# A change to a kernel

A Trainium2 kernel in raw Bass. Each change is traced through the code before it is run; then its result is given, and at the end why.

## The inputs

From the reference program:

~~~python
D_MODEL = 1024
BATCH = 1
SEQ = 1024
DEPTH = 1
DEC_BATCH = 8
DEC_SEQ = 4
PAST_LEN = 1024
PAGE_SIZE = 128
HEAD_DIM = 64
NSA_HEADS = 8
NSA_GROUPS = 2
NSA_HPG = NSA_HEADS // NSA_GROUPS
RET_HEADS = 4
RET_DK = 64
RET_DV = 64
MEM_HEADS = 4
N_MEM = 256
CMP_BLK = 32
CMP_STRIDE = 16
CMP_HID = 256
SLC_BLK = 64
N_SEL = 16
WINDOW = 512
Q_BLK = 128
RET_CHUNK = 128
N_EXPERTS = 32
TOP_K = 4
D_FF = 1024
SWIGLU_LIMIT = 7.0
SWIGLU_ALPHA = 1.702
MOE_BLK = 128
EPS = 1e-6
NEG = -1e30
BIG = 1e9
ROPE_BASE = 10000.0
SLC_RATIO = SLC_BLK // CMP_STRIDE
CMP_OVL = CMP_BLK // CMP_STRIDE - 1
NSA_Q_COLS = NSA_HEADS * HEAD_DIM
NSA_KV_COLS = 2 * NSA_GROUPS * HEAD_DIM
NSA_GATE_COLS = 3 * NSA_HEADS
RET_QK_COLS = RET_HEADS * RET_DK
RET_V_COLS = RET_HEADS * RET_DV
MEM_Q_COLS = MEM_HEADS * HEAD_DIM
SPLIT_SIZES = (NSA_Q_COLS, NSA_KV_COLS, NSA_KV_COLS, NSA_KV_COLS, NSA_GATE_COLS,
               RET_QK_COLS, RET_QK_COLS, RET_V_COLS, RET_V_COLS, MEM_Q_COLS)
~~~

The reference program's inputs, by name, type and shape:

~~~text
x_prompt: float32 [1, 1024, 1024]
x_sample: float32 [8, 4, 1024]
mem_prompt: float32 [1, 256, 1024]
cache_cmp_kv: float32 [1, 80, 128, 2, 2, 64]
cache_slc_kv: float32 [1, 80, 128, 2, 2, 64]
cache_win_kv: float32 [1, 8, 512, 2, 2, 64]
state_ret: float32 [1, 8, 4, 64, 64]
cache_mem_kv: float32 [1, 8, 256, 2, 4, 64]
page_table: int32 [8, 8]
norm1_g: float32 [1, 1024]
w_in: float32 [1, 1024, 2584]
q_norm_g: float32 [1, 64]
k_norm_cmp_g: float32 [1, 64]
k_norm_slc_g: float32 [1, 64]
k_norm_win_g: float32 [1, 64]
cmp_pe_k: float32 [1, 32, 64]
cmp_w1_k: float32 [1, 2048, 256]
cmp_w2_k: float32 [1, 256, 64]
cmp_pe_v: float32 [1, 32, 64]
cmp_w1_v: float32 [1, 2048, 256]
cmp_w2_v: float32 [1, 256, 64]
ret_norm_g: float32 [1, 64]
mem_norm_g: float32 [1, 1024]
w_mem_kv: float32 [1, 1024, 512]
mem_q_norm_g: float32 [1, 64]
mem_k_norm_g: float32 [1, 64]
w_out: float32 [1, 1024, 1024]
norm2_g: float32 [1, 1024]
w_router: float32 [1, 1024, 32]
b_router: float32 [1, 32]
w_up: float32 [1, 32, 1024, 2048]
b_up: float32 [1, 32, 2048]
w_down: float32 [1, 32, 1024, 1024]
b_down: float32 [1, 32, 1024]
~~~

## The kernel

This version passes the check below. Parts that the changes do not touch are left out, as marked.

~~~python
import concourse.bass as bass
from concourse import mybir
from contextlib import ExitStack
ALU = mybir.AluOpType
ACT = mybir.ActivationFunctionType
AX = mybir.AxisListType
F32 = mybir.dt.float32
BF16 = mybir.dt.bfloat16
I32 = mybir.dt.int32
P = 128
D = 1024
KC = D // P
S = 1024
PT = S // P
DB, QS = 8, 4
SR = DB * QS
T = S + SR
NT = PT + 1
HD = 64
# ... lines 20 to 23 left out
CQ, CKC, CKS, CKW, CGT, CRQ, CRK, CRV, CRG, CMQ = 0, 512, 768, 1024, 1280, 1304, 1560, 1816, 2072, 2328
# ... lines 25 to 32 left out
NE, TOPK, FF = 32, 4, 1024
ALPHA, LIMIT = 1.702, 7.0
CAP = 176
# ... lines 36 to 40 left out
NG = -(-CAP // 32)
# ... lines 42 to 87 left out
    ds = np.zeros((P, 4, SR))
# ... lines 89 to 112 left out
    at, packed = {}, []
# ... lines 114 to 153 left out
def phase_project(nc, k):
    i, o, at, C = k.i, k.o, k.at, k.C
    NA = NT + MT
    REST = (IN - 2048) // 4
    SL = [(0, 512), (512, 512), (1024, 512), (1536, 512), (2048, 368), (2416, 168)]
# ... lines 159 to 161 left out
    with ExitStack() as ctx:
        sb = lambda n, s, d=F32: ctx.enter_context(nc.sbuf_tensor(n, s, d))
        ps = lambda n, s, d=F32: ctx.enter_context(nc.psum_tensor(n, s, d))
        sem = k.sem
# ... lines 166 to 196 left out
        s_sT, s_sTm, s_o, s_R = sem("ret_scores"), sem("ret_scores_masked"), sem("ret_out"), sem("ret_state_updated")
# ... lines 198 to 209 left out
        def _(sp):
# ... lines 211 to 215 left out
            def load_w(n):
                c0, cn = SL[n]
# ... lines 218 to 274 left out
            for j in range(2):
                last = NA - 1 if (NA - 1) % 2 == j else NA - 2
# ... lines 277 to 299 left out
        def _(pe):
# ... lines 301 to 332 left out
            def project_sample():
# ... lines 334 to 344 left out
                for c in range(KC):
                    for n in range(4):
                        c0 = 2048 + REST * n
# ... lines 348 to 413 left out
        def _(act):
# ... lines 415 to 441 left out
            def evict_sample():
# ... lines 443 to 453 left out
                for n in range(4):
                    c0 = 2048 + REST * n
# ... lines 456 to 510 left out
        def _(dve):
            n_dc = [0]
            def link(ins):
                n_dc[0] += 1
                ins.then_inc(s_dc, 1)
                dve.wait_ge(s_dc, n_dc[0])
# ... lines 517 to 529 left out
            def norm(t):
# ... lines 531 to 559 left out
                src = zz[:R, CRQ:CRQ + 512].rearrange("p (h x) -> p h x", x=32)
# ... lines 561 to 600 left out
def phase_compress(nc, k):
    i, o, at, C, B = k.i, k.o, k.at, k.C, k.B
# ... lines 603 to 605 left out
    with ExitStack() as ctx:
        sb = lambda n, s, d=F32: ctx.enter_context(nc.sbuf_tensor(n, s, d))
        ps = lambda n, s, d=F32: ctx.enter_context(nc.psum_tensor(n, s, d))
        sem = k.sem
# ... lines 610 to 636 left out
        s_t, s_te = sem("pairs_transposed"), [sem("pairs_evicted_dve"), sem("pairs_evicted_act")]
# ... lines 638 to 645 left out
        s_sg, s_rms, s_rrt, s_st, s_out, s_gt = (sem("silu_sigmoid"), sem("ret_mean_square"), sem("ret_root"), sem("state_updated"),
# ... lines 647 to 836 left out
        def _(dve):
            n_dc = [0]
            def link(ins):
                n_dc[0] += 1
                ins.then_inc(s_dc, 1)
                dve.wait_ge(s_dc, n_dc[0])
            parts = ((P, slice(0, PT), 0, 4 * PT), (SR, slice(PT, NT), 4 * PT, 4 * NT))
            def sample_operands():
# ... lines 845 to 849 left out
                for h in range(4):
                    last = nc.vector.tensor_tensor(vz[:, h], k.rvs[:, h * 64:h * 64 + 64].unsqueeze(1).broadcast_to([SR, DB, HD]),
# ... lines 852 to 868 left out
            def sample_state():
                dve.wait_ge(s_ro, 1)
                for a in range(2):
                    last = nc.vector.tensor_copy(k.oret[:SR, PT, :].rearrange("p (i a e) -> p a i e", i=2, a=2)[:, a], ret_o[a][:])
                last.then_inc(s_rc, 1)
                dve.wait_ge(s_rd, 1)
                for m in range(2):
                    f = st[:, m].rearrange("p b e -> p (b e)")
                    last = nc.vector.scalar_tensor_tensor(out=f, in0=f, scalar=C[:, at["decay"]][:, 2 + m:3 + m], in1=ret_d[m][:],
# ... lines 878 to 885 left out
            def gates():
                dve.wait_ge(s_sg, 2)
                dve.wait_ge(s_s, 16 * 3)
                for R, ts, a, b in parts:
                    hv = lambda x: x[:R, ts].rearrange("p t (h d) -> p (t h) d", d=64)
                    link(nc.vector.tensor_tensor(k.rg[:R, ts], k.rg[:R, ts], silu[:R, ts], ALU.mult))
                    last = nc.vector.tensor_tensor(hv(k.rg), hv(k.rg), gain[:R].unsqueeze(1).broadcast_to([R, b - a, HD]), ALU.mult)
# ... lines 893 to 934 left out
def phase_prompt(nc, k):
    i, o, at, C, B = k.i, k.o, k.at, k.C, k.B
    wide = lambda x: UNITS[x][1] >= 4 and UNITS[x][0] in ("L", "W")
    win = lambda qt: list(range(max(0, qt - 4), qt + 1))
    UNITS = []
# ... lines 940 to 965 left out
    NPT, LAG = 4, 2
# ... lines 967 to 971 left out
    with ExitStack() as ctx:
        sb = lambda n, s, d=F32: ctx.enter_context(nc.sbuf_tensor(n, s, d))
        ps = lambda n, s, d=F32: ctx.enter_context(nc.psum_tensor(n, s, d))
        sem = k.sem
# ... lines 976 to 979 left out
        spare = [t[:].rearrange("p t x -> p (t x)") for t in (k.rg, k.oret, k.rT)]
# ... lines 981 to 989 left out
        s_sc, s_nm, s_ex, s_p = sem("scores_done"), sem("neg_max_ready"), sem("exp_done"), sem("p_scaled")
        s_t, s_te = sem("p_transposed"), sem("pT_evicted")
        s_rt, s_re = sem("ret_transposed"), sem("ret_evicted")
        s_pv, s_o = sem("value_step_done"), sem("attn_out_copied")
# ... lines 994 to 1017 left out
        def _(pe):
            ident = C[:, at["ident"]]
            def scores(x):
# ... lines 1021 to 1031 left out
                elif kind == "M":
                    for h in range(4):
                        b = 64 * (h % 2)
                        c0 = 512 * (h % 2) + 256 * (h // 2)
# ... lines 1036 to 1063 left out
            def turn(y):
# ... lines 1065 to 1076 left out
                else:
                    p = pbuf(qt, c)
                    for n, (j, kt) in enumerate(part):
                        for g in range(G):
                            c0 = base(kind) + j * P
                            mm = nc.tensor.transpose(out[:, (2 * n + g) * P:(2 * n + g + 1) * P], p[:, g, c0:c0 + P], ident)
                mm.then_inc(s_t, 1)
            def values(y):
# ... lines 1085 to 1087 left out
                src = PTs[y % NPT]
# ... lines 1089 to 1131 left out
        def _(act):
            def exponentials(x):
# ... lines 1134 to 1141 left out
                if kind == "M":
                    if qt:
                        act.wait_ge(s_t, last_step[("M", qt - 1, 0)] + 1)
                    for h in range(4):
                        c0 = 512 * (h % 2) + 256 * (h // 2)
# ... lines 1147 to 1154 left out
                for g in range(G):
                    if wide(x) and g:
                        act.wait_ge(s_nm, ex_by[x])
                    src = sc[g][:, 0:w] if wide(x) else t[:, 512 * g:512 * g + w]
# ... lines 1159 to 1162 left out
            def evict(y):
                x, part = STEPS[y]
                kind = UNITS[x][0]
                w = NCMP if kind == "C" else P
                n = 512 if kind in ("C", "M") else 2 * P * len(part)
                act.wait_ge(s_t, y + 1)
                if y >= NPT:
                    act.wait_ge(s_pv, y - NPT + 1)
                nc.scalar.copy(PTs[y % NPT][:w, 0:n], ptp[y % 2][:w, 0:n]).then_inc(s_te, 1)
            for t in range(NT):
                act.wait_ge(s_rt, t + 1)
                src = op[t % 2][:, 0:2 * P].rearrange("p (m x) -> p m x", m=2)[:, :, :rows(t)]
# ... lines 1175 to 1185 left out
        def _(dve):
            n_dc = [0]
            def link(ins):
                n_dc[0] += 1
                ins.then_inc(s_dc, 1)
                dve.wait_ge(s_dc, n_dc[0])
# ... lines 1192 to 1237 left out
            def output(n):
# ... lines 1239 to 1243 left out
                else:
                    dve.wait_ge(s_pv, last_q[qt] + 1)
                    nc.vector.tensor_copy(k.mixT[:, 0:4, q], op[qt % 2][:].rearrange("p (c x) -> p c x", c=HPG)).then_inc(s_o, 1)
# ... lines 1247 to 1271 left out
def load_caches(eng, k, pool):
    for b in range(DB // 2):
        for pg in range(PAGES):
# ... lines 1275 to 1278 left out
            src = k.i["cache_slc_kv"][0, bass.ds(page, 1)].rearrange("o t k g d -> (o t) (k g d)")
            eng.dma_start(k.nat[:, b, pg, :], src).then_inc(k.s_cache_pool if pool else k.s_cache, 16)
        if not pool:
            w = k.i["cache_win_kv"][0, b].rearrange("(m p) k g d -> p m (k g d)", p=P)
            eng.dma_start(k.natw[:, b], w).then_inc(k.s_cache, 16)
def load_w_out(sp, k, half):
    wv = k.i["w_out"][0]
    c0 = slice(half * 512, half * 512 + 512)
    for c in range(4):
        for g in range(G):
            r0 = (4 * g + c) * HD
            sp.dma_start(k.w_out[half][64 * g:64 * g + 64, c, :], wv[r0:r0 + HD, c0]).then_inc(k.s_w_out[half], 16)
    sp.dma_start(k.w_out[half][:, 4:8, :], wv[512:1024, c0].rearrange("(c p) n -> p c n", p=P)).then_inc(k.s_w_out[half], 16)
def phase_sample(nc, k):
    i, o, at, C, B = k.i, k.o, k.at, k.C, k.B
    NB = DB // 2
    SL, NS, WN, NW, CM = 0, 1024, 1056, 1568, 1600
# ... lines 1296 to 1298 left out
    with ExitStack() as ctx:
        sb = lambda n, s, d=F32: ctx.enter_context(nc.sbuf_tensor(n, s, d))
        ps = lambda n, s, d=F32: ctx.enter_context(nc.psum_tensor(n, s, d))
        sem = k.sem
        nat, natw = k.nat, k.natw
# ... lines 1304 to 1317 left out
        gr, gm = sb("gate_rows", [P, 2, 3]), sb("gate_all", [P, 24])
# ... lines 1319 to 1322 left out
        s_t, s_te = sem("cache_transposed"), [sem("cacheT_evicted_dve"), sem("cacheT_evicted_act")]
# ... lines 1324 to 1329 left out
        def load_half(eng, c0, pages, semaphore):
            for b in range(NB):
                for pg in pages:
                    n = (NB + b) * PAGES + pg
                    page = eng.value_load(k.pages[0:1, n:n + 1], min_val=0, max_val=i["cache_slc_kv"].shape[1] - 1)
                    src = i["cache_slc_kv"][0, bass.ds(page, 1)].rearrange("o t k g d -> (o t) (k g d)")
                    eng.dma_start(nat[:, b, pg, c0:c0 + P], src[:, c0:c0 + P]).then_inc(semaphore[b], 16)
        def load_window_half(eng, c0, semaphore):
            for b in range(NB):
                w = i["cache_win_kv"][0, NB + b].rearrange("(m p) k g d -> p m (k g d)", p=P)
                eng.dma_start(natw[:, b, :, c0:c0 + P], w[:, :, c0:c0 + P]).then_inc(semaphore[b], 16)
# ... lines 1341 to 1365 left out
        def _(pe):
            ident = C[:, at["ident"]]
            four = range(4)
            def turn(ch):
# ... lines 1370 to 1375 left out
                for u in four:
# ... lines 1377 to 1380 left out
                    if n >= 3:
                        for e in range(2):
                            pe.wait_ge(s_te[e], evicted(n - 2, e))
                    for m in four:
                        if st == 2:
                            src = nat_m[2 * u + j][:, m % 2, (m // 2) * P:(m // 2 + 1) * P]
                        else:
                            src = nat[:, u, 4 * j + m, 0:P] if j < 2 else natw[:, u, m, 0:P]
                        mm = nc.tensor.transpose(tp[n % 3][:, m, :], src, ident)
                    mm.then_inc(s_t, 1)
            def score(ch):
                st, j = CHUNKS[ch]
                for e in range(2):
                    pe.wait_ge(s_te[e], evicted(4 * ch + 4, e))
# ... lines 1395 to 1416 left out
            def turn_p(st):
                pe.wait_ge(s_p, st + 1)
                for j in range(3):
                    c0 = (SL, SL + 512, WN)[j]
# ... lines 1421 to 1462 left out
            for e in range(2):
                pe.wait_ge(s_te[e], evicted(20, e))
# ... lines 1465 to 1493 left out
            for e in range(2):
                pe.wait_ge(s_te[e], evicted(32, e))
# ... lines 1496 to 1498 left out
        def evict_keys(eng, copy, ch, e):
            for u in range(4):
# ... lines 1501 to 1503 left out
                eng.wait_ge(s_t, n + 1)
                if ch >= 2:
                    eng.wait_ge(s_kb, ch - 1)
                copy(kT[:, ch % 2, u, :], tp[n % 3][:].rearrange("p a b -> p (a b)")).then_inc(s_te[e], 1)
        @block.scalar
        def _(act):
            def exponential(out, src, bias, total, n):
                act.wait_ge(s_nm, n)
                nc.scalar.activation(out, src, ACT.Exp, bias=bias, accum_out=total).then_inc(s_ex, 1)
# ... lines 1513 to 1532 left out
        def _(dve):
            n_dc = [0]
            def link(ins):
                n_dc[0] += 1
                ins.then_inc(s_dc, 1)
                dve.wait_ge(s_dc, n_dc[0])
# ... lines 1539 to 1585 left out
            def mix(st):
                dve.wait_ge(s_ot, 1 if st == 0 else 3)
                for g in range(G):
                    h = slice(64 * g, 64 * g + 64)
                    src = sW[h, 0:P].rearrange("p (b y c q) -> p b y c q", b=NB, y=2, q=QS)[:, :, g]
                    dst = k.mixT[h, 0:4, S + 16 * st:S + 16 * st + 16].rearrange("p c (b q) -> p b c q", q=QS)
                    last = nc.vector.tensor_copy(dst, src)
                last.then_inc(s_mix, 1)
# ... lines 1594 to 1596 left out
            for st in range(2):
                for g in range(G):
                    h = slice(64 * g, 64 * g + 64)
                    src = k.qT[h, :, S + 16 * st:S + 16 * st + 16].rearrange("p c (b q) -> p b c q", q=QS)
                    dst = Qf[h, st, :].rearrange("p (b y c q) -> p b y c q", b=NB, y=2, q=QS)[:, :, g]
                    nc.vector.tensor_copy(dst, src)
            for a in range(2):
                h = slice(64 * a, 64 * a + 64)
                for m in range(2):
                    for y in range(2):
                        dst = Qm_all[h].rearrange("p (x y m r) -> p x y m r", x=4, y=2, m=2)[:, :, y, m, 16 * y + (2 * m + a) * QS:16 * y + (2 * m + a + 1) * QS]
                        src = k.mqT[h, m, S:T].rearrange("p (x y q) -> p x y q", y=2, q=QS)[:, :, y]
                        last = nc.vector.tensor_copy(dst, src)
            last.then_inc(s_q, 1)
# ... lines 1611 to 1633 left out
            for a in range(2):
                h = slice(64 * a, 64 * a + 64)
                for m in range(2):
                    for y in range(2):
                        c0 = (2 * y + m) * P
                        src = sW[h, c0:c0 + P].rearrange("p (x y h q) -> p x y h q", x=4, y=2, q=QS)[:, :, y, 2 * m + a]
                        last = nc.vector.tensor_copy(k.mixT[h, 6 + m, S:T].rearrange("p (x y q) -> p x y q", y=2, q=QS)[:, :, y], src)
            last.then_inc(s_mix, 1)
# ... lines 1642 to 1650 left out
def phase_moe(nc, k):
    i, at, C, B = k.i, k.at, k.C, k.B
    with ExitStack() as ctx:
        sb = lambda n, s, d=F32: ctx.enter_context(nc.sbuf_tensor(n, s, d))
        ps = lambda n, s, d=F32: ctx.enter_context(nc.psum_tensor(n, s, d))
        sem = k.sem
        w = k.w_out
        nat = k.nat[:].rearrange("p b s x -> p (b s x)")
        natw = k.natw[:].rearrange("p b m x -> p (b m x)")
        mix = k.mixT[:].rearrange("p c t -> p (c t)")
        wr = sb("w_router", [P, KC, NE])
        g2, br = k.qT[:, 0, 0:D], k.qT[:, 1, 0:NE]
        gain = k.qT[:, 3, 0:D]
# ... lines 1664 to 1666 left out
        x = [natw[:, D * j:D * j + D] for j in range(2)]
        x2 = [natw[:, 2 * D + D * j:2 * D + D * j + D] for j in range(2)]
        h = [sb(f"h{j}", [P, D]) for j in range(2)]
        hT_e = sb("hT_e", [P, KC, P])
        ss, eps = sb("ss_e", [P, 4 * NT]), sb("eps_e", [P, 1])
        ebase, ones, gT = sb("expert_base", [P, NE]), sb("ones_r", [P, P]), sb("gain_T", [P, KC])
        quarters, gain_s = sb("same_row_of_quarters", [P, 4, 32]), sb("gain_s", [P, 256])
        hot, M = sb("onehot", [P, 2, TOPK, NE]), sb("chosen", [P, NT, NE])
# ... lines 1675 to 1685 stand in the diff
        idx, gate = sb("row_index", [P, 8 * NE], I32), k.rT[:].rearrange("p a b -> p (a b)")[:, 0:8 * NE]
        idx_n, gate_n, bu_n = sb("row_index_cur", [P, 4, 8], I32), sb("gates_cur", [P, 2, 8]), sb("b_up_cur", [P, 4, 16])
        xg = sb("x_rows", [P, NG, 256])
        ysb = natw[:, 0:NG * 256].rearrange("p (a x) -> p a x", a=NG)
        wide = lambda n: natw[:, NG * 256 + 2 * CAP * n:NG * 256 + 2 * CAP * (n + 1)].rearrange("p (b n) -> p b n", b=2)
        gl, ln, sg, gm = (wide(n) for n in range(4))
        old = k.rg_oret[:]
        hT, yT = (old[:, n * KC * PAD:(n + 1) * KC * PAD].rearrange("p (c n) -> p c n", c=KC) for n in range(2))
        aT = old[:, 2 * KC * PAD:2 * KC * PAD + KC * CAP].rearrange("p (c n) -> p c n", c=KC)
        bu_o, bd = sb("b_up_cur_o", [P, 16]), sb("b_down_cur", [P, 8])
        got_o, turned_o = sb("slot_rows_o", [32, 32, 2]), sb("slot_columns_o", [32, 2, 32])
# ... lines 1697 to 1709 left out
        s_o, s_x2, s_ss, s_ms, s_rt, s_h = (sem("e_projected"), sem("x2_ready"), sem("e_squares"), sem("e_mean_square"),
                                            sem("e_root"), sem("h_ready"))
        s_t, s_te, s_ted, s_r, s_l = (sem("x2_transposed"), sem("e_hT_ready"), sem("e_hT_ready_dve"), sem("e_routed"),
                                      sem("logits_ready"))
        s_st = [sem(f"x2_h_stored{j}") for j in range(2)]
        s_m, s_rk, s_e, s_ge, s_d, s_sc = (sem("chosen_ready"), sem("ranks_done"), sem("gate_diff"), sem("gate_exp_done"),
                                           sem("dest_ready"), sem("slots_scattered"))
        s_one, s_gT, s_wr, s_sq = sem("ones_ready"), sem("gain_turned"), sem("router_scaled"), sem("sample_squares_summed")
        s_pc, s_fi, s_ri, s_pd = sem("partial_counts"), sem("first_expert_ready"), sem("gate_sum_inverted"), sem("sample_gates_ready")
        s_ct, s_pl, s_or = sem("rows_counted"), sem("places_ready"), sem("order_spread")
# ... lines 1720 to 1725 stand in the diff
        s_xg, s_hT = [sem(f"rows_gathered{a}") for a in range(NG)], sem("rowsT_ready")
        s_bu, s_up, s_gl, s_ln, s_sg, s_gm, s_a = (sem("b_up_ready"), sem("up_done"), sem("glu_ready"), sem("lin_ready"),
# ... lines 1728 to 1734 left out
        by_quarter = lambda ap: ap.rearrange("p (c b j) -> p b c j", b=4, c=KC)
        parts = lambda ap: ap.rearrange("p (b c j) -> p b c j", b=4, c=KC)
        blocks = lambda ap: ap.rearrange("p (c b j) -> p c b j", b=4, j=32)
        half = lambda ap, n: ap.rearrange("p (b y x) -> p y b x", b=4, y=2)[:, n]
        h_quarters = k.h_dram.rearrange("r (b x) -> (r b) x", b=4)
        acc_quarters = k.acc_dram.rearrange("r (b x) -> (r b) x", b=4)
        slots = k.slot_dram.rearrange("e r w -> (e r) w")
        flat = [k.early[:].rearrange("p a b n -> p (a b n)"), nat, mix]
        tiles = [t[:, D * j:D * j + D] for t in flat for j in range(8)]
        summed, natural = tiles[0:NT], tiles[NT:2 * NT]
# ... lines 1745 to 1751 left out
        def need(eng, semaphore, value, absorb=False):
            if isinstance(value, int) and value <= 0:
                return
            eng.wait_ge(semaphore, value)
            if absorb and not isinstance(value, int):
                eng.sem_inc(s_carry, 1)
        def overflow(eng, body):
            eng.wait_ge(s_ov, 1)
            nblk = eng.value_load(obe[0:1, NOB:NOB + 1], min_val=0, max_val=NOB)
            with eng.If(nblk > 0):
                with eng.Fori(0, NOB) as b:
                    with eng.If(b < nblk):
                        body(b)
        def ordered_expert(eng, n):
            at_place = first[0:1, 0:1] if n == 0 else k.order[0:1, PLACES[n]:PLACES[n] + 1]
# ... lines 1767 to 1774 stand in the diff
            wu = i["w_up"][0].rearrange("e (k p) (h q n) -> e p k h q n", p=P, h=2, q=2)
            wd = i["w_down"][0].rearrange("e (q k p) n -> e p q k n", p=P, q=2)
            pick = lambda ap, e: ap[bass.ds(e, 1)].rearrange("o p k n -> (o p) k n")
# ... lines 1778 to 1786 left out
            def load_up(e, q):
                for h in range(2):
                    sp.dma_start(U[q][:, h], pick(wu[:, :, :, h, q, :], e)).then_inc(s_u[q], 16)
# ... lines 1790 to 1794 left out
            sp.dma_start(g2, i["norm2_g"].broadcast_to([P, D])).then_inc(s_g, 16)
# ... lines 1796 to 1800 left out
            for t in range(PT):
                if t + 2 < NT:
                    load_x(t + 2)
                if t == PT - 1:
                    sp.wait_ge(s_fi, 1)
                    e0 = ordered_expert(sp, 0)
                    load_up(e0, 0)
# ... lines 1808 to 1823 stand in the diff
                e = ordered_expert(sp, n)
                for q in range(2):
                    sp.wait_ge(s_up, 8 * n + 4 * q - 4)
                    load_up(e, q)
                sp.wait_ge(s_dn, 8 * n)
                load_down(e)
            def body(b):
                start = sp.value_load(obs[0:1, bass.ds(b, 1)], min_val=0, max_val=NE * TROWS - OB)
                need(sp, s_ix, b + NE, absorb=True)
                sp.dma_start(got_o[0:4], slots[bass.ds(start, OB), :].rearrange("(a i) w -> a i w", i=32)).then_inc(s_io, 16)
                e = overflow_expert(sp, b)
                for q in range(2):
                    need(sp, s_up, 8 * (b + NE) + 4 * q - 4)
                    load_up(e, q)
# ... lines 1838 to 1843 left out
            for t in ORDER:
                sp.dma_start(summed[t][:rows(t)], k.acc_dram[t * P:t * P + rows(t), :]).then_inc(s_out[t], 16)
            sp.wait_ge(s_fin, 16 * NT)
        @block.gpsimd
        def _(pool):
            at_rows = lambda ap: bass.IndirectOffsetOnAxis(ap=ap, axis=0)
# ... lines 1850 to 1859 left out
            for t in range(PT):
                pool.wait_ge(s_d, t + 1)
                for j in range(TOPK):
                    nc.gpsimd.indirect_dma_start(out=slots, out_offset=at_rows(dest[:, t, j:j + 1]),
                                                 in_=pair[:, t, j, :], in_offset=None).then_inc(s_sc, 16)
            pool.wait_ge(s_d, NT)
# ... lines 1866 to 1879 stand in the diff
                    pool.wait_ge(s_ix, n + 3)
                    gather(n + 2, placed(n + 2), groups_of[n + 2])
            def body(b):
                index = lambda a: idx_o[:, a:a + 1]
                need(pool, s_ix, b + NE + 1, absorb=True)
# ... lines 1885 to 1888 left out
        def _(pe):
            ident = C[:, at["ident"]]
            def out(t, n):
                if t >= 2:
                    pe.wait_ge(s_x2, 2 * t - 3 + n)
                if t == 0:
                    pe.wait_ge(s_w[n], 16 * 9)
                for c in range(KC):
                    mm = nc.tensor.matmul(op[t % 2][n][:], k.mixT[:, c, t * P:t * P + P], w[n][:, c, :],
                                          start=(c == 0), stop=(c == KC - 1))
                mm.then_inc(s_o, 1)
            def out_sample(n, chunks):
                if chunks[0] == 0:
                    pe.wait_ge(s_x2, 2 * PT - 3 + n)
                for c in chunks:
                    for b in range(4):
                        mm = nc.tensor.matmul(op[0][n][32 * b:32 * b + 32, 0:P], k.mixT[:, c, S:T],
                                              w[n][:, c, :].rearrange("p (c b j) -> p b c j", b=4, j=32)[:, b],
                                              start=(c == 0), stop=(c == KC - 1))
                if chunks[-1] == KC - 1:
                    mm.then_inc(s_o, 1)
            def turn(t):
                for y in range(2):
                    pe.wait_ge(s_x2, 2 * t + 1 + y)
                    if t >= 1:
                        pe.wait_ge(s_te, 2 * t - 1 + y)
                    for b in range(4):
                        c0 = (2 * b + y) * P
                        mm = nc.tensor.transpose(tp[y][:, b, :], x2[t % 2][:, c0:c0 + P], ident)
                    mm.then_inc(s_t, 1)
            def turn_sample(y):
                pe.wait_ge(s_x2, 2 * PT + 1 + y)
# ... lines 1921 to 1930 stand in the diff
                mm.then_inc(s_r, 1)
            def router_sample(y):
                if y == 0:
                    pe.wait_ge(s_te, 2 * PT + 1)
# ... lines 1935 to 1948 left out
                nc.tensor.matmul(rk[:R, 0:NE], B[:, at["before"]][:, :R], M[:, t, :], start=False, stop=True).then_inc(s_rk, 1)
            out(0, 0)
            out(0, 1)
            pe.wait_ge(s_b, 32)
# ... lines 1953 to 1965 stand in the diff
                if t == PT - 1:
                    pe.wait_ge(s_d, t - 2)
# ... lines 1968 to 1975 left out
            turn(PT - 1)
# ... lines 1977 to 1986 stand in the diff
            nc.tensor.matmul(op[1][1][:, 64:65], quarters[:].rearrange("p q j -> p (q j)"), ss[:, PT:PT + 1], start=True, stop=True).then_inc(s_sq, 1)
# ... lines 1988 to 2027 left out
        def _(act):
            def square(t, n):
                act.wait_ge(s_x2, 2 * t + 1 + n)
                if t >= 2 and n == 0:
                    act.wait_ge(s_st[t % 2], 32 * (t // 2))
                nc.scalar.activation(half(h[t % 2][:], n), half(x2[t % 2], n), ACT.Square,
                                     accum_out=ss[:, (t if n == 0 else NT + t):(t if n == 0 else NT + t) + 1]).then_inc(s_ss, 1)
            def root(t):
                act.wait_ge(s_ms, t + 1)
                nc.scalar.activation(ss[:, 2 * NT + t:2 * NT + t + 1], ss[:, NT + t:NT + t + 1], ACT.Sqrt,
                                     scale=1.0 / D, bias=eps[:]).then_inc(s_rt, 1)
            def evict(t):
                for y in range(2):
                    act.wait_ge(s_t, 2 * t + 1 + y)
                    if t >= 1 and y == 0:
                        act.wait_ge(s_r, t)
                    nc.scalar.copy(hT_e[:, 4 * y:4 * y + 4, :], tp[y][:]).then_inc(s_te, 1)
# ... lines 2045 to 2049 left out
            bdn = i["b_down"][0].rearrange("e (c p) -> (e c) p", p=P).rearrange("(t r) p -> r t p", r=P)
            act.dma_start(braw[:, 0:4, :], bup).then_inc(s_b, 16)
# ... lines 2052 to 2064 stand in the diff
            act.wait_ge(s_t, 2 * PT + 1)
            act.wait_ge(s_r, PT)
            nc.scalar.copy(hT_e[:, 0, :], tp[0][:, 0, :]).then_inc(s_te, 1)
            act.wait_ge(s_x2, 2 * NT)
            act.wait_ge(s_st[0], 32 * 4)
            nc.scalar.activation(h[0][:, 0:256], x2[0][:, 0:256], ACT.Square, accum_out=ss[:, PT:PT + 1]).then_inc(s_ss, 1)
            act.wait_ge(s_sq, 1)
            nc.scalar.activation(ss[:, 2 * NT + PT:2 * NT + PT + 1], op[1][1][:, 64:65], ACT.Sqrt, scale=1.0 / D, bias=eps[:]).then_inc(s_rt, 1)
            nc.scalar.activation(spare[:, 1:2], eps[:], ACT.Exp)
            gates(PT)
            act.wait_ge(s_ri, 1)
            for j in range(TOPK):
# ... lines 2077 to 2084 stand in the diff
                    need(act, s_yr, groups(n) + a + 1)
                    nc.scalar.activation(ysb[:, a, :], ysb[:, a, :], ACT.Copy, scale=gate(a)).then_inc(s_ys, 1)
            placed = lambda n: (lambda a: gate_n[:, n % 2, a:a + 1])
            def body(n, N, e, behind=None):
                need(act, s_yT, n * 8)
                if isinstance(n, int):
                    nc.scalar.copy(gate_n[:, n % 2], gate[:, bass.ds(e * 8, 8)]).then_inc(s_gn, 1)
                nc.scalar.copy(bd[:], k.bdT[:, bass.ds(e * 8, 8)]).then_inc(s_bd, 1)
                for c in range(8):
                    need(act, s_gl, n * 8 + c + 1)
                    nc.scalar.activation(sg[:, c % 2, :N], gl[:, c % 2, :N], ACT.Sigmoid, scale=ALPHA).then_inc(s_sg, 1)
# ... lines 2096 to 2115 left out
            for m, t in enumerate(ORDER):
                R = rows(t)
                dst = k.o["xp"][0, t * P:t * P + P, :] if t < PT else k.o["xs"].rearrange("b s d -> (b s) d")
                if m % 2 == 1:
                    act.wait_ge(s_out[t], 16)
                    nc.scalar.copy(in_order(natural[t][:R]), stored(summed[t][:R])).then_inc(s_nat[1], 1)
# ... lines 2122 to 2124 left out
        def _(dve):
# ... lines 2126 to 2128 left out
            def link(ins):
                n_dc[0] += 1
                ins.then_inc(s_dc, 1)
                dve.wait_ge(s_dc, n_dc[0])
            def rows_out(t, n):
                dve.wait_ge(s_o, 2 * t + 1 + n)
                if n == 0:
                    dve.wait_ge(s_x[t % 2], 16 * (t // 2 + 1))
                    if t >= 2:
                        dve.wait_ge(s_st[t % 2], 32 * (t // 2))
                dst = x2[t % 2].rearrange("p (b y c j) -> p y c b j", b=4, y=2, c=4)[:, n]
                V.tensor_tensor(dst, blocks(op[t % 2][n][:]), blocks(x[t % 2][:, n * 512:n * 512 + 512]), ALU.add).then_inc(s_x2, 1)
            def rows_out_sample(n):
                dve.wait_ge(s_o, 2 * PT + 1 + n)
                if n == 0:
                    dve.wait_ge(s_x[0], 16 * 8)
                    dve.wait_ge(s_st[0], 32 * 4)
                V.tensor_tensor(x2[0][:, n * P:n * P + P], op[0][n][:, 0:P], x[0][:, n * P:n * P + P], ALU.add).then_inc(s_x2, 1)
# ... lines 2147 to 2152 left out
            def normed(t):
                width = D if t < PT else 256
                V.scalar_tensor_tensor(out=h[t % 2][:, :width], in0=x2[t % 2][:, :width], scalar=ss[:, 3 * NT + t:3 * NT + t + 1],
                                       in1=gain if t < PT else gain_s[:], op0=ALU.mult, op1=ALU.mult).then_inc(s_h, 1)
            def choose(t):
                R = rows(t)
                L = k.logits[:R, t % 2, :]
# ... lines 2160 to 2165 left out
                V.tensor_scalar(gd[:R, t % 2, :], v8[:R, 0:TOPK], v8[:R, 0:1], None, ALU.subtract).then_inc(s_e, 1)
                link(V.tensor_copy(f8[:R], i8[:R, 0:TOPK]))
                link(V.tensor_tensor(hot[:R, t % 2], ex[:R].unsqueeze(1).broadcast_to([R, TOPK, NE]), bc(f8[:R], NE), ALU.is_equal))
                link(V.tensor_reduce(M[:R, t, :], hot[:R, t % 2].rearrange("p j e -> p e j"), AX.X, ALU.add))
# ... lines 2170 to 2174 left out
            def destinations(t):
                R = rows(t)
# ... lines 2177 to 2190 stand in the diff
                link(V.scalar_tensor_tensor(out=far[:], in0=rk[:, 64:64 + NE], scalar=float(NE), in1=ex, op0=ALU.mult, op1=ALU.subtract))
                link(V.tensor_reduce(firstf[:, 0:1], far[:], AX.X, ALU.min))
                link(V.tensor_scalar(far[:], far[:], firstf[:, 0:1], -FAR, ALU.is_equal, ALU.mult))
                link(V.tensor_tensor(slot[:], far[:], ex, ALU.mult))
                link(V.tensor_reduce(firstf[:, 1:2], slot[:], AX.X, ALU.add))
                V.tensor_scalar(first[:], firstf[:, 1:2], -1.0 / FAR, None, ALU.mult).then_inc(s_fi, 1)
            V.memset(eps[:], EPS)
# ... lines 2198 to 2201 left out
            V.tensor_copy(pair[:, :, :, 0], bc(k.tok[:, 0:PT], TOPK))
            for j in range(TOPK):
# ... lines 2204 to 2212 left out
            for t in range(PT):
# ... lines 2214 to 2221 left out
                if t == 0:
# ... lines 2223 to 2225 left out
                    V.tensor_copy(k.buT[:], tp[0][:].rearrange("p a b -> p (a b)"))
                    V.tensor_copy(k.bdT[:], tp[1][:, 0:2, :].rearrange("p a b -> p (a b)")).then_inc(s_bc, 1)
                    dve.wait_ge(s_bc, 1)
                    lin = k.buT[:].rearrange("p (e c) -> p e c", e=NE)[:, :, 8:16]
                    V.tensor_scalar(lin, lin, 1.0, None, ALU.add)
                    dve.wait_ge(s_gT, 1)
                    link(V.tensor_copy(gT[:], rk[:, 256:256 + KC]))
                    V.tensor_tensor(wr[:], wr[:], bc(gT[:], NE), ALU.mult).then_inc(s_wr, 1)
                    for b in range(4):
                        V.tensor_copy(gain_s[32 * b:32 * b + 32, :], gain[32 * b:32 * b + 32, 256 * b:256 * b + 256])
# ... lines 2236 to 2242 stand in the diff
            rows_out_sample(1)
# ... lines 2244 to 2254 stand in the diff
            link(V.scalar_tensor_tensor(out=mine[:, 0:1], in0=op[1][0][:NE, NE:NE + 1], scalar=float(NE), in1=C[:NE, at["part"]],
                                        op0=ALU.mult, op1=ALU.subtract))
            link(V.tensor_scalar(bigger[:], k.key[:NE], mine[:, 0:1], None, ALU.is_gt))
            link(V.tensor_reduce(mine[:, 1:2], bigger[:], AX.X, ALU.add))
# ... lines 2259 to 2261 left out
            def take_x(n, ng):
                for a in range(ng):
                    need(dve, s_xg[a], 16 * gathers(a, n + 1), absorb=True)
                    V.transpose(hT[:, :, 32 * a:32 * a + 32], xg[:, a, :].rearrange("p (c j) -> p c j", c=KC)).then_inc(s_hT, 1)
            def give_y(n, ng):
                need(dve, s_yT, n * 8 + 8, absorb=True)
                need(dve, s_acc, groups(n) * 16, absorb=True)
                for a in range(ng):
                    V.transpose(ysb[:, a, :].rearrange("p (c j) -> p c j", c=KC), yT[:, :, 32 * a:32 * a + 32]).then_inc(s_yr, 1)
            def prepare(n, e):
                if n >= 4:
                    dve.wait_ge(s_acc, 16 * groups(n - 3))
                V.tensor_copy(idx_n[:, n % 4], idx[:, bass.ds(e * 8, 8)]).then_inc(s_ix, 1)
                V.tensor_copy(bu_n[:, n % 4], k.buT[:, bass.ds(e * 16, 16)]).then_inc(s_bu, 1)
            def body(n, N, bu, behind=None):
                need(dve, s_bu, n + 1)
                for c in range(8):
                    b = c % 2
                    need(dve, s_up, n * 8 + c + 1)
                    V.tensor_scalar(gl[:, b, :N], up[b][:, 0, :N], bu[:, c:c + 1], LIMIT, ALU.add, ALU.min).then_inc(s_gl, 1)
                    V.tensor_scalar(ln[:, b, :N], up[b][:, 1, :N], bu[:, 8 + c:9 + c], 1.0 - LIMIT, ALU.add, ALU.max).then_inc(s_ln, 1)
                    need(dve, s_sg, n * 8 + c + 1)
                    V.tensor_tensor(gm[:, b, :N], gl[:, b, :N], sg[:, b, :N], ALU.mult).then_inc(s_gm, 1)
# ... lines 2285 to 2289 left out
            def overflow_list():
# ... lines 2291 to 2308 left out
                link(V.tensor_reduce(obf, ob, AX.X, ALU.add))
                link(V.tensor_scalar(obf, obf, float(NE - 1), None, ALU.min))
                V.tensor_copy(obe[:, 0:NOB], obf)
                link(V.tensor_tensor(ob, ex.unsqueeze(1).broadcast_to([P, NOB, NE]), bc(obf, NE), ALU.is_equal))
                link(V.tensor_tensor(ob, ob, st.unsqueeze(1).broadcast_to([P, NOB, NE]), ALU.mult))
                link(V.tensor_reduce(osf, ob, AX.X, ALU.add))
                link(V.scalar_tensor_tensor(out=osf, in0=C[:, at["blk"]], scalar=float(OB), in1=osf, op0=ALU.mult, op1=ALU.add))
                V.tensor_scalar(obs[:], osf, float(NE * TROWS - OB), None, ALU.min).then_inc(s_ov, 1)
            def columns_of(n_is, mine, rows_in, columns, everywhere, index):
# ... lines 2318 to 2323 left out
                ins.then_inc(s_is, 1)
# ... lines 2325 to 2331 stand in the diff
                    ins = V.transpose(turned[:, h_, w_, :], got[:, h_, :, w_])
# ... lines 2333 to 2340 stand in the diff
                    prepare(n + 2, ordered_expert(dve, n + 2))
                body(n, RUN_WIDTHS[n], bu_n[:, n % 4], n - 1 if n else None)
# ... lines 2343 to 2345 left out
            def block_body(b):
# ... lines 2347 to 2351 left out
                V.tensor_copy(bu_o[:], k.buT[:, bass.ds(e * 16, 16)]).then_inc(s_bu, 1)
# ... lines 2353 to 2355 left out
            for m, t in enumerate(ORDER):
                if m % 2 == 0:
                    R = rows(t)
                    dve.wait_ge(s_out[t], 16)
                    V.tensor_copy(in_order(natural[t][:R]), stored(summed[t][:R])).then_inc(s_nat[0], 1)
def program(nc, i, o, at):
    k = Ctx()
    k.i, k.o = i, o
    with ExitStack() as ctx:
        taken = []
        def sem(name):
            taken.append(nc.alloc_semaphore(name))
            return taken[-1]
# ... lines 2369 to 2372 left out
        k.sem = sem
        k.at = {n: slice(a, a + w) for n, (a, w) in at.items()}
        dram = lambda n, s, d=F32: nc.dram_tensor(n, s, d, kind="Internal").ap()
        k.h_dram, k.acc_dram = dram("h_rows", (T + PAD, D)), dram("summed_rows", (T + PAD, D))
        k.slot_dram = dram("slot_tokens_gates", (NE, TROWS, 2))
        sb = lambda n, s, d=F32: ctx.enter_context(nc.sbuf_tensor(n, s, d))
        k.C = sb("tables_sb", [P, i["tables_a"].shape[1]])
# ... lines 2380 to 2382 left out
        k.buT, k.bdT = sb("b_up_T", [P, NE * 16]), sb("b_down_T", [P, NE * 8])
        k.early = sb("w_up0", [P, 2, KC, 512])
        with ExitStack() as att:
# ... lines 2386 to 2424 left out
            with ExitStack() as dec:
                k.nat = dec.enter_context(nc.sbuf_tensor("cache_rows", [P, DB // 2, PAGES, 256], F32))
                k.natw = dec.enter_context(nc.sbuf_tensor("window_rows", [P, DB // 2, 4, 256], F32))
# ... lines 2428 to 2452 left out
    (tables_a, tables_b), at, tokens, slots = shape_tables()
# ... lines 2454 to 2466 left out
~~~

## The check

Each version is built for the chip and then run in the instruction-level simulator with its race detector on. The run must end, and the outputs must be finite and agree with the reference within bounds. A version can fail by a data race, a semaphore race, a deadlock, NaN or inf, wrong values, a read of memory that it has not written, or a refusal by the build. The simulator fills memory that was never written with NaN and refuses most reads of bytes that still belong to an earlier tile.

## Change 1, to the kernel above

~~~diff
--- before.py
+++ after.py
@@ -1675,11 +1675,12 @@
         v8, i8, f8 = sb("top8", [P, 8]), sb("top8_at", [P, 8], mybir.dt.uint32), sb("top4_at", [P, TOPK])
         gd, gs = sb("gate_exp", [P, 2, TOPK]), sb("gate_sum", [P, 2])
         pair = sb("token_gate", [P, PT, TOPK, 2])
-        slot, hd, df = sb("slot", [P, NE]), sb("slot_hot", [P, TOPK, NE]), sb("destf", [P, TOPK])
+        slot, hd = sb("slot", [P, NE]), sb("slot_hot", [P, TOPK, NE])
         dest, pair_s, dest_s = sb("dest", [P, PT, TOPK], I32), sb("token_gate_s", [P, 2]), sb("dest_s", [P, 1], I32)
         mine, bigger, hot32, number = sb("own_key", [NE, 2]), sb("bigger", [NE, NE]), sb("place_hot", [NE, NE]), sb("expert_number", [NE, P])
         far, firstf, first = sb("first_far_behind", [P, NE]), sb("first_f", [P, 2]), sb("first_expert", [P, 1], I32)
-        spare = sb("table_trigger", [P, 2])
+        spare = sb("table_trigger", [P, 3])
+        slots0 = sb("first_slots", [P, 4])
         U = [k.early[:], nat.rearrange("p (h c n) -> p h c n", h=2, c=KC)]
         Dn = mix[:, 0:8 * D].rearrange("p (q c n) -> p q c n", q=2, c=4)
         got, turned = sb("slot_rows", [P, 2, 32, 2]), sb("slot_columns", [P, 2, 2, 32])
@@ -1720,6 +1721,7 @@
         s_b, s_bt, s_bc, s_n = sem("bias_loaded"), sem("bias_transposed"), sem("bias_ready"), sem("order_ready")
         s_u = [sem(f"up_piece_loaded{q}") for q in range(2)]
         s_wd = [sem(f"down_piece_loaded{q}") for q in range(2)]
+        s_i0, s_hs = sem("first_slots_loaded"), sem("sample_h_stored")
         s_il, s_io, s_is, s_ix = sem("slots_loaded"), sem("block_slots_loaded"), sem("slots_spread"), sem("row_index_ready")
         s_tu, s_rp, s_gc, s_gn = sem("slots_turned"), sem("slots_replicated"), sem("gate_columns_ready"), sem("gates_cur_ready")
         s_z, s_ov = sem("buffers_zeroed"), sem("overflow_listed")
@@ -1767,8 +1769,12 @@
             return eng.value_load(at_place, min_val=0, max_val=NE - 1)
         def overflow_expert(eng, b):
             return eng.value_load(obe[0:1, bass.ds(b, 1)], min_val=0, max_val=NE - 1)
+        def load_first_slots(eng, e, quads):
+            src = k.slot_dram[bass.ds(e, 1), 0:P, 0:1].rearrange("o (a j) w -> (o j) a w", j=32)
+            with nc.allow_non_contiguous_dma(reason="one list, small"):
+                for q in quads:
+                    eng.dma_start(slots0[32 * q:32 * q + 32, :].unsqueeze(2), src).then_inc(s_i0, 16)
         def load_slots(eng, h):
-            eng.wait_ge(s_sc, 16 * (PT * TOPK + 1))
             eng.dma_start(got[:, h], k.slot_dram[16 * h:16 * h + 16, 0:256, :].rearrange("e (a i) w -> e a (i w)", i=32)).then_inc(s_il, 16)
         @block.sync
         def _(sp):
@@ -1808,16 +1814,17 @@
                 sp.wait_ge(s_h, t + 1)
                 sp.dma_start(k.acc_dram[t * P:t * P + P, :], x2[t % 2]).then_inc(s_st[t % 2], 16)
                 sp.dma_start(k.h_dram[t * P:t * P + P, :], h[t % 2][:]).then_inc(s_st[t % 2], 16)
-            sp.wait_ge(s_o, 2 * NT)
-            load_up(e0, 1)
             sp.wait_ge(s_h, NT)
             for b in range(4):
-                c0 = slice(256 * b, 256 * b + 256)
-                sp.dma_start(k.h_dram[S:T, c0], h[0][32 * b:32 * b + 32, 0:256]).then_inc(s_st[0], 16)
-                sp.dma_start(k.acc_dram[S:T, c0], x2[0][32 * b:32 * b + 32, 0:256]).then_inc(s_st[0], 16)
+                sp.dma_start(k.h_dram[S:T, 256 * b:256 * b + 256], h[0][32 * b:32 * b + 32, 0:256]).then_inc(s_hs, 16)
+            sp.wait_ge(s_sc, 16 * (PT * TOPK + 1))
+            load_first_slots(sp, e0, (0, 1))
             load_slots(sp, 0)
+            for b in range(4):
+                sp.dma_start(k.acc_dram[S:T, 256 * b:256 * b + 256], x2[0][32 * b:32 * b + 32, 0:256]).then_inc(s_st[0], 16)
             for a in range(groups_of[0]):
                 sp.wait_ge(s_xg[a], 16)
+            load_up(e0, 1)
             load_down(e0)
             sp.wait_ge(s_n, 1)
             for n in range(1, NE):
@@ -1866,14 +1873,16 @@
             pool.wait_ge(s_pd, 1)
             nc.gpsimd.indirect_dma_start(out=slots, out_offset=at_rows(dest_s[:]), in_=pair_s[:], in_offset=None).then_inc(s_sc, 16)
             placed = lambda n: (lambda a: idx_n[:, n % 4, a:a + 1])
-            pool.wait_ge(s_st[0], 32 * 4 + 128)
+            pool.wait_ge(s_st[0], 32 * 4)
             pool.wait_ge(s_st[1], 32 * 4)
+            pool.wait_ge(s_hs, 64)
             pool.wait_ge(s_ix, 1)
             gather(0, placed(0), groups_of[0])
             nc.gpsimd.memset(yT, 0.0)
             nc.gpsimd.memset(got_o[:], 0.0).then_inc(s_z, 1)
             pool.wait_ge(s_ix, 2)
             gather(1, placed(1), groups_of[1])
+            pool.wait_ge(s_st[0], 32 * 4 + 64)
             for n in range(NE):
                 add_rows(n, placed(n), groups_of[n])
                 if n + 2 < NE:
@@ -1921,10 +1930,10 @@
                 pe.wait_ge(s_te, 2 * PT - 1 + y)
                 nc.tensor.transpose(tp[y][:, 0, :], x2[0][:, y * P:y * P + P], ident).then_inc(s_t, 1)
             def router(t):
-                pe.wait_ge(s_te, 2 * t + 2)
                 if t >= 1:
                     pe.wait_ge(s_l, t)
                 for y in range(2):
+                    pe.wait_ge(s_te, 2 * t + 1 + y)
                     for b in range(4):
                         mm = nc.tensor.matmul(rp[:, 0:NE], hT_e[:, 4 * y + b, :], wr[:, 2 * b + y, :],
                                               start=(y == 0 and b == 0), stop=(y == 1 and b == 3))
@@ -1953,13 +1962,15 @@
             for m in range(6):
                 mm = nc.tensor.transpose(tp[m // 4][:, m % 4, :], braw[:, m, :], ident)
             mm.then_inc(s_bt, 1)
+            out(1, 0)
             pe.wait_ge(s_one, 2)
             for c in range(KC):
                 mm = nc.tensor.matmul(rk[:, 256 + c:257 + c], gain[0:1, c * P:c * P + P], ones[0:1, 0:1], start=True, stop=True)
             mm.then_inc(s_gT, 1)
             for t in range(1, PT):
-                out(t, 0)
-                if t == 1:
+                if t >= 2:
+                    out(t, 0)
+                else:
                     pe.wait_ge(s_bc, 1)
                     pe.wait_ge(s_wr, 1)
                 turn(t - 1)
@@ -1977,10 +1988,10 @@
             out_sample(0, range(0, 4))
             router(PT - 1)
             out_sample(0, range(4, KC))
-            out_sample(1, range(0, 6))
+            out_sample(1, range(0, 4))
             ranks(PT - 1)
             turn_sample(0)
-            out_sample(1, range(6, KC))
+            out_sample(1, range(4, KC))
             router_sample(0)
             turn_sample(1)
             pe.wait_ge(s_ss, 2 * PT + 1)
@@ -2052,13 +2063,15 @@
             act.dma_start(braw[:, 4:6, :], bdn).then_inc(s_b, 16)
             act.wait_ge(s_one, 1)
             for t in range(PT):
+                if t >= 1:
+                    evict(t - 1)
                 square(t, 0)
                 if t >= 1:
-                    evict(t - 1)
                     gates(t - 1)
+                if t == PT - 1:
+                    nc.scalar.activation(spare[:, 2:3], eps[:], ACT.Sqrt)
+                    evict(t)
                 square(t, 1)
-                if t == PT - 1:
-                    evict(t)
                 root(t)
             gates(PT - 1)
             nc.scalar.activation(spare[:, 0:1], eps[:], ACT.Sqrt)
@@ -2077,8 +2090,10 @@
                 last = nc.scalar.activation(pair_s[SR * j:SR * j + SR, 1:2], gd[:SR, PT % 2, j:j + 1], ACT.Copy,
                                             scale=gs[:SR, PT % 2:PT % 2 + 1])
             last.then_inc(s_pd, 1)
+            act.wait_ge(s_sc, 16 * (PT * TOPK + 1))
+            load_first_slots(act, ordered_expert(act, 0), (2, 3))
             load_slots(act, 1)
-            act.wait_ge(s_ix, 1)
+            act.wait_ge(s_ix, 2)
             nc.scalar.copy(gate, spread[:, 8 * NE:16 * NE]).then_inc(s_gc, 1)
             def scaled(n, gate, ng):
                 for a in range(ng):
@@ -2177,14 +2192,13 @@
                 dve.wait_ge(s_rk, t + 1)
                 link(V.tensor_tensor(slot[:R], rk[:R, 0:NE], ebase[:R], ALU.add))
                 link(V.tensor_tensor(hd[:R], hot[:R, t % 2], slot[:R].unsqueeze(1).broadcast_to([R, TOPK, NE]), ALU.mult))
-                link(V.tensor_reduce(df[:R], hd[:R], AX.X, ALU.add))
                 if t < PT:
-                    V.tensor_copy(dest[:, t, :], df[:])
+                    V.tensor_reduce(dest[:, t, :], hd[:], AX.X, ALU.add)
                     link(invert(t))
                     V.tensor_scalar(pair[:, t, :, 1], gd[:, t % 2, :], gs[:, t % 2:t % 2 + 1], None, ALU.mult).then_inc(s_d, 1)
                 else:
                     for j in range(TOPK):
-                        last = V.tensor_copy(dest_s[SR * j:SR * j + SR], df[:SR, j:j + 1])
+                        last = V.tensor_reduce(dest_s[SR * j:SR * j + SR], hd[:SR, j, :], AX.X, ALU.add)
                     last.then_inc(s_d, 1)
             def first_expert():
                 dve.wait_ge(s_pc, 1)
@@ -2236,7 +2250,8 @@
                 if t == PT - 1:
                     destinations(t - 1)
                 scale_of(t)
-                normed(t)
+                if t < PT - 1:
+                    normed(t)
             choose(PT - 1)
             rows_out_sample(0)
             destinations(PT - 1)
@@ -2244,11 +2259,12 @@
             dve.wait_ge(s_t, 2 * NT)
             dve.wait_ge(s_r, PT)
             V.tensor_copy(hT_e[:, 1, :], tp[1][:, 0, :]).then_inc(s_ted, 1)
+            normed(PT - 1)
             scale_of(PT)
             choose(PT)
-            normed(PT)
             invert(PT).then_inc(s_ri, 1)
             destinations(PT)
+            normed(PT)
             dve.wait_ge(s_ct, 1)
             V.tensor_tensor(k.cnt[:], op[1][0][:, 0:NE], far[:], ALU.subtract)
             V.scalar_tensor_tensor(out=k.key[:], in0=op[1][0][:, 0:NE], scalar=float(NE), in1=ex, op0=ALU.mult, op1=ALU.subtract)
@@ -2325,7 +2341,10 @@
                 need(dve, s_is, n_is + 2, absorb=mine)
                 V.tensor_scalar(index[:], everywhere[:, 0], 4.0, C[:, at["quarter"]], ALU.mult, ALU.add).then_inc(s_ix, 1)
             dve.wait_ge(s_n, 1)
-            experts = [ordered_expert(dve, n) for n in range(2)]
+            e0, e1 = (ordered_expert(dve, n) for n in range(2))
+            dve.wait_ge(s_i0, 64)
+            V.tensor_scalar(idx_n[:, 0, 0:4], slots0[:], 4.0, C[:, at["quarter"]], ALU.mult, ALU.add).then_inc(s_ix, 1)
+            V.tensor_copy(bu_n[:, 0], k.buT[:, bass.ds(e0 * 16, 16)]).then_inc(s_bu, 1)
             dve.wait_ge(s_il, 32)
             for h_ in range(2):
                 for w_ in range(2):
@@ -2333,8 +2352,7 @@
             ins.then_inc(s_tu, 1)
             dve.wait_ge(s_rp, 1)
             link(V.tensor_scalar(idx[:], spread[:, 0:8 * NE], 4.0, C[:, at["quarter"]], ALU.mult, ALU.add))
-            for n in range(2):
-                prepare(n, experts[n])
+            prepare(1, e1)
             for n in range(NE):
                 take_x(n, groups_of[n])
                 if n + 2 < NE:
~~~

### Trace

1. The diff, hunk by hunk.
- 1675: `df` removed, `spare` becomes [P,3], new `slots0` [P,4].
- 1720: new semaphores `s_i0`, `s_hs`.
- 1767: new `load_first_slots`. `load_slots` loses its `s_sc` wait.
- 1808 (SP): the `s_o` wait is gone, `load_up(e0, 1)` moves down, and sample h stores count on `s_hs`. List loads follow, then sample acc stores (64 on `s_st[0]`).
- 1866 (Pool): gather 0 waits `s_st[0]` 128 and `s_hs` 64. `s_st[0]` 192 is awaited after gather 1.
- 1921, 1953, 1977 (PE): per-half `s_te` waits, `out(1,0)` earlier, sample chunks split 4 and 4.
- 2052, 2077 (ACT): evict before square, a Sqrt preload, list loads, `s_ix` wait 2.
- 2177 (DVE): reductions straight into int32 `dest` and `dest_s`.
- 2236, 2244: `normed(PT-1)` and `normed(PT)` moved later.
- 2325, 2333: `idx_n[:,0,0:4]` comes from `slots0`; `prepare(1, e1)` alone remains.

2. Does `load_first_slots` carry the right shape and values? The source is one expert, rows 0:128, word 0, viewed as [32,4,1] with (j, a) = row 32a+j. The destination is 32 partitions by 4 columns with a trailing 1. Four quads fill 128 partitions, and 4 x 16 = 64 matches `dve.wait_ge(s_i0, 64)`. SP gives 32 and ACT 32, and only the full total is awaited, as the Trainium skill requires in "DMA: Bandwidth & Descriptors". The formula `4*token + quarter` equals the one for `idx`. This agrees.

3. Are four columns enough for `groups_of[0]`? `NG` is 6. The expert run at n = 0 is the one from `first_expert`, which takes `AX.X, ALU.min` over the partial counts, so it is a lightly loaded one. The mean load is 1056*4/32 = 132. `groups_of` itself is left out. Nothing printed shows a value above 4.

4. May ACT read `first` without waiting on `s_fi`? ACT passes `act.wait_ge(s_ri, 1)`. DVE increments it in `invert(PT)`, after the loop. `first_expert` runs earlier on DVE, at `t == PT - 1` of that loop. The vector queue is FIFO, so the value is present.

5. `s_sc` waits: SP and ACT each wait 16*33 = 528 before their list loads and `load_slots`. Each removed wait is replaced on its own engine.

6. `s_ix`: 1 follows the slots0 conversion, 2 follows `link(idx)` and `prepare(1)`. ACT reads `spread` after 2, thus after DVE's read of that PSUM bank. Pool gather 1 waits 2 and gather 2 waits 3. `s_bu` reaches 1, then 2, as before. The counts close.

7. PE: `out(1, 0)` writes `op[1][0]`, increments `s_o` to 3 in the same order, and needs neither `s_x2` nor `s_bc`. `router(t)` reads half y after `s_te` = 2t+1+y. ACT rewrites half 0 only after `s_r` = t. Sample chunks keep `start` at c = 0 and `stop` at c = 7 in `op[0][1]`. No order is lost.

8. ACT deadlock question: at t = 7, `evict(7)` precedes `square(7,1)` and needs `s_t` 16. `turn(7)` needs `s_x2` 16 and `s_te` 14. PE's earlier `s_d` 5 and `ranks` need gates already issued. `square(7,1)` is not among those needs, so there is no cycle.

9. DVE: `normed(7)` reads `x2[1]`, while the sample rows write `x2[0]`. `normed(PT)` writes `h[0]` after `scale_of(PT)`, which follows the root of the square ACT wrote there. The new int32 reductions sum one nonzero integer per row below 2^24 in fp32, so values are exact. Whether the builder objects to that output dtype is not shown.

10. `s_st[0]` 128: could sample acc increments fill it? They are issued after `s_h` NT, and DVE passed `dve.wait_ge(s_st[0], 32 * 4)` before that. Thus 128 is complete before any sample store is issued.

11. `load_up(e0, 1)` and `load_down(e0)` write `nat` and `mix`. The removed `s_o` 2*NT wait is implied, because `normed(PT)` follows both sample projections. PE's mixT reads are finished.

12. What else did the old `pool.wait_ge(s_st[0], 32 * 4 + 128)` before gather 0 protect? Besides h rows it covered the reads of `x2[0]` by the sample acc stores. `x2[0]` is `natw` columns 2048:3072, and the stores read 2048:2304. Expert buffers also sit in `natw`: `wide(n)` starts at 1536 + 352n. So `gl` is 1536:1888, `ln` 1888:2240, `sg` 2240:2592. `ln[:,1]` starts at 1888+176 = 2064, inside 2048:2304. `sg[:,0]` starts at 2240, also inside.

13. Which path now orders expert 0's writes after those reads? SP issues the four acc stores and goes on. Body 0 on DVE, c = 0, writes `ln[:,0]` from 1888. ACT then writes `sg[:,0]` from 2240 after `s_gl` 1. At c = 1 DVE writes `ln[:,1]` from 2064. The needs are `s_bu` 1, `s_up`, and before them `take_x` with `s_xg[a]` 16. Gather 0 waits `s_st[0]` 128, `s_st[1]` 128, `s_hs` 64, `s_ix` 1: none counts an acc sample store. `prepare(1)` needs `s_il`, whose SP load was issued before the acc stores. `s_u[0]` for e0 comes from a load issued earlier still.

14. Can the later Pool wait for 192 close it? It stands after gather 1, and its first dependants are `add_rows(0)`, which follow body 0's outputs. DVE and ACT do not need it for c = 0 or 1. Can SP queue order close it? The first half of the up projection (c = 0..3) uses `U[0]`, and the Trainium skill, "DMA: Bandwidth & Descriptors", says completion is not FIFO per issuing engine, only the full semaphore count does. The parts of the PE, ACT and DVE bodies left out could hold a wait, but no printed line does. The read and the write stay unordered.

15. Weighing: lists, counts and PE/ACT reordering hold. The uncovered pair is the SP read of `x2[0]` columns 2048:2304 against ACT's `sg` and DVE's `ln` writes of expert 0. It depends on no data, only on missing ordering. The int32 reduction and `groups_of[0]` are lesser doubts. The forecast is a data race in `natw`.

Verdict before the run: it fails with a data race (chance of passing: 24 in 100).

### Result

The version was refused by the build.

~~~text
ValueError: Not accumulating in float32! This might be a precision bug. Fix or silence `with nc.allow_low_precision(reason=...):`
  line 2455, in program: phase_moe(nc, k)
  line 2139, in phase_moe: @block.vector
  line 2230, in _: destinations(t - 2)
  line 2196, in destinations: V.tensor_reduce(dest[:, t, :], hd[:], AX.X, ALU.add)
~~~

## Trying a fix

The builder stops at line 2196, reached through `destinations(t - 2)` at line 2230: `V.tensor_reduce(dest[:, t, :], hd[:], AX.X, ALU.add)` asks for an add reduction whose output is not float32. `dest` is I32, and so is `dest_s`, which the sample branch now reduces into in the same way. The change set this off by dropping the float32 `df` and its `tensor_copy`. Step 9's exactness argument does not bear on this dtype check. In this fix both sums get a float32 destination, completion through `link`, then a conversion. After the linked product `hd`, `slot` is dead until the next overwrite, so `slot[:R, 0:TOPK]` can hold the four sums. Bringing `df` back would also do, but this keeps its removal and takes no new SBUF.

~~~diff
--- before.py
+++ after.py
@@ -2193,11 +2193,12 @@
                 link(V.tensor_tensor(slot[:R], rk[:R, 0:NE], ebase[:R], ALU.add))
                 link(V.tensor_tensor(hd[:R], hot[:R, t % 2], slot[:R].unsqueeze(1).broadcast_to([R, TOPK, NE]), ALU.mult))
+                link(V.tensor_reduce(slot[:R, 0:TOPK], hd[:R], AX.X, ALU.add))
                 if t < PT:
-                    V.tensor_reduce(dest[:, t, :], hd[:], AX.X, ALU.add)
+                    V.tensor_copy(dest[:, t, :], slot[:, 0:TOPK])
                     link(invert(t))
                     V.tensor_scalar(pair[:, t, :, 1], gd[:, t % 2, :], gs[:, t % 2:t % 2 + 1], None, ALU.mult).then_inc(s_d, 1)
                 else:
                     for j in range(TOPK):
-                        last = V.tensor_reduce(dest_s[SR * j:SR * j + SR], hd[:SR, j, :], AX.X, ALU.add)
+                        last = V.tensor_copy(dest_s[SR * j:SR * j + SR], slot[:SR, j:j + 1])
                     last.then_inc(s_d, 1)
             def first_expert():
~~~

Both reductions now write float32, and the copies convert as the passing version did. `link` orders the product before `slot` is overwritten and the sums before the copies; no tile is added. The main risk is the hidden second fault of steps 12 to 14: expert 0's writes of `ln` and `sg` in `natw` are not visibly ordered after the sample stores from `x2[0]`. That risk is large enough to put a pass below even. Chance of passing: 42 in 100.

The patched version failed with a data race.

~~~text
RaceCondition: Single-core race (core 0)
WRITE(window_rows) without proper synchronization with prior op READ(window_rows) that updates x2_h_stored0 to 144, but this WRITE only waited on x2_h_stored0 >= 128 since its last clear or decrement (1 increments before that are not counted). The prior op is SDMA packets on HWDGE queue of SP (qSPDynamicHW) engines 0,1,2,3,4,5,6,7,8,9,10,11,12,13,14,15 (#276 on engine 0).
Prior Instruction I-10644 :  SP DMACopy out=[dt.float32@summed_rows_set+1048576:[[1024, 32], [1, 256]]] in=[dt.float32@window_rows_set+2048:[[4096, 32], [1, 256]]] queue=qSPDynamicHW mode=Copy oob_is_err=True cce_op=AluOpType.bypass single_packet=False ant_dge_precooked=True  update:S[x2_h_stored0]+=16
[cut]
~~~

### A second try, on top of the first

The first fault is gone and its patch held; the run now shows one that it hid, which steps 12 to 14 forecast. The message names SP's read of `window_rows` from column 2048, on 32 partitions of 256 columns: the first sample acc store, raising `s_st[0]` from 128 to 144. The write counted only 128; its own instruction is cut, so expert 0's `ln` or `sg` is the likely writer. The change lowered Pool's wait before gather 0 from 256 to 128 and left 192 until after gather 1, so `s_xg` no longer carries the stores' completion to DVE. A repair must order all four stores before body 0. One DVE wait for 192 ahead of the expert loop does so, and reaches ACT through `s_gl`; Pool's early gathers stay as the change placed them.

~~~diff
--- before.py
+++ after.py
@@ -2355,4 +2355,5 @@
             link(V.tensor_scalar(idx[:], spread[:, 0:8 * NE], 4.0, C[:, at["quarter"]], ALU.mult, ALU.add))
             prepare(1, e1)
+            dve.wait_ge(s_st[0], 32 * 4 + 64)
             for n in range(NE):
                 take_x(n, groups_of[n])
~~~

The count closes: four tiles give 128 and four sample stores give 64, so 192 means that every read of `x2[0]` has ended. DVE's `ln` writes follow the wait, and ACT's `sg` writes follow `s_gl`, which DVE raises later. SP issues these stores without needing the expert loop, so no cycle appears. Remaining risks are a writer in left-out lines ahead of the wait and a later fault past expert 0; a pass is likelier than not. Chance of passing: 79 in 100.

The patched version passed the check.

The pass confirms both patches together: the build accepts the float32 sum, and the race no longer shows; the patched version was not run on a chip. The added wait cures the race, and gives up letting DVE's `take_x(0)` and `gl` start beside the sample stores. The second try's "A repair must order all four stores before body 0" asks too much: only writes to the bytes that the stores read, in columns 2048:2304, need that order. The first try's "Both reductions now write float32" should read one: a single reduction into `slot` now serves both branches. That no left-out line still needs the old contents of `slot` is borne out by the pass, not by printed lines. Calling `ln` or `sg` the writer stays a likelihood.

## Why change 1 failed

The rule for the build comes from the message: an add reduction whose output is not float32 is refused unless `nc.allow_low_precision(reason=...)` silences the check. Before the change, `V.tensor_reduce(df[:R], hd[:R], AX.X, ALU.add)` met it, and `V.tensor_copy(dest[:, t, :], df[:])` did the cast.

The rule for the race is that a compute engine may rewrite bytes only once its write is ordered after every DMA that reads them, here by the full count of those DMAs, awaited by that engine or by something ordered before its write. Before the change, Pool's `pool.wait_ge(s_st[0], 32 * 4 + 128)` ahead of gather 0 supplied that order. In the failing version, DVE reached expert 0 through `s_xg` without it.

On a chip. The build refuses this version, so no program exists and nothing reaches a chip.

The trace in hindsight. Step 9 stopped too early. It says "Whether the builder objects to that output dtype is not shown" and moves on, and step 15 calls this a lesser doubt. The check lists a refusal by the build among the failures, and `dest` and `dest_s` are declared `I32`. The exact sum below 2^24 is right but answers a different question. A build refusal also comes before any race, so the ranking in step 15 was reversed.

The race itself was real. Steps 12 to 14 hold: the first run past the build reported the unordered read that they name. The verdict was wrong about which fault would show first.

To carry over. When a change drops a float32 intermediate and lets an add reduction write its final tile directly, look up the declared dtype of that output: if it is not float32, the build refuses it unless the check is silenced. Exact values do not answer the builder's check. A refusal by the build can also hide a race, so a race found by reading still has to be mended.
